# A change to a kernel

A Trainium2 kernel in raw Bass. Each change is traced through the code before it is run; then its result is given, and at the end why.

## The inputs

From the reference program:

~~~python
D_MODEL = 1024
BATCH = 1
SEQ = 256
DEPTH = 1
MEM_LEN = 256
NORM_EPS = 1e-6
SSD_HEAD_DIM = 64
SSD_HEADS = D_MODEL // SSD_HEAD_DIM
SSD_INNER = SSD_HEADS * SSD_HEAD_DIM
SSD_GROUPS = 4
SSD_HEADS_PER_GROUP = SSD_HEADS // SSD_GROUPS
SSD_STATE = 128
SSD_CONV = 4
SSD_CHUNK = 128
SSD_CONV_CH = SSD_INNER + 2 * SSD_GROUPS * SSD_STATE
FOX_HEAD_DIM = 128
FOX_HEADS = D_MODEL // FOX_HEAD_DIM
FOX_INNER = FOX_HEADS * FOX_HEAD_DIM
Q_BLOCK = 128
N_BRANCH = 2
IN_SPLITS = (SSD_INNER, SSD_CONV_CH, SSD_HEADS, FOX_INNER, FOX_INNER, FOX_INNER, FOX_HEADS, N_BRANCH * D_MODEL)
IN_COLS = sum(IN_SPLITS)
X_HEADS = 4
X_HEAD_DIM = D_MODEL // X_HEADS
N_EXPERTS = 32
TOP_K = 4
D_EXPERT = D_MODEL
SWIGLU_ALPHA = 1.702
SWIGLU_LIMIT = 7.0
EXPERT_BLOCK = 128
kernel_name = 'hybrid_ssd_fox_moe_layer'
~~~

The reference program's inputs, by name, type and shape:

~~~text
x: float32 [1, 256, 1024]
mem: float32 [1, 256, 1024]
norm_mix_g: float32 [1, 1024]
w_in: float32 [1, 1024, 8216]
conv_w: float32 [1, 4, 2048]
conv_b: float32 [1, 2048]
dt_bias: float32 [1, 16]
a_log: float32 [1, 16]
d_skip: float32 [1, 16]
ssd_norm_g: float32 [1, 1024]
w_ssd_branch: float32 [1, 1024, 1024]
b_forget: float32 [1, 8]
w_fox_branch: float32 [1, 1024, 1024]
b_gates: float32 [1, 2, 1024]
w_out: float32 [1, 1024, 1024]
norm_cross_g: float32 [1, 1024]
norm_mem_g: float32 [1, 1024]
w_cross_q: float32 [1, 1024, 1024]
w_cross_kv: float32 [1, 1024, 2048]
w_cross_o: float32 [1, 1024, 1024]
norm_ffn_g: float32 [1, 1024]
w_router: float32 [1, 1024, 32]
b_router: float32 [1, 32]
w_expert_in: float32 [1, 32, 1024, 2048]
b_expert_in: float32 [1, 32, 2048]
w_expert_out: float32 [1, 32, 1024, 1024]
b_expert_out: float32 [1, 32, 1024]
norm_final_g: float32 [1024]
~~~

## The kernel

This version passes the check below. Parts that the changes do not touch are left out, as marked.

~~~python
from contextlib import ExitStack
import numpy as np
import concourse.bass as bass
from concourse import mybir
D = 1024
S = 256
P = 128
KT = D // P
TB = S // P
SSD_H, SSD_P = 16, 64
SSD_G = 4
FOX_H = 8
X_H, X_D = 4, 256
NE, TOPK = 32, 4
DE = 1024
SLOTS = 64
MAX_EXTRA = S // SLOTS - 1
MAX_ITEMS = NE + TOPK * S // SLOTS
NI = 64
EARLY = 5
EPS = 1e-6
LIMIT, ALPHA = 7.0, 1.702
NO_SLOT = 4096.0
MASKED = -1e30
FOX_SCALE = 128 ** -0.5
X_SCALE = X_D ** -0.5
C_Z, C_XBC, C_DT, C_Q, C_K, C_V, C_F, C_G = 0, 1024, 3072, 3088, 4112, 5136, 6160, 6168
def layer_program(nc, x, mem, norm_mix_g, w_in, conv_w, conv_b, dt_bias, a_log, d_skip, ssd_norm_g,
# ... lines 29 to 31 left out
    ALU = mybir.AluOpType
    ACT = mybir.ActivationFunctionType
    AX = mybir.AxisListType
    units = []
    def add(name, w, col0, *numbers):
        for n in numbers:
            units.append((name, n, w[:, col0 + 256 * n:col0 + 256 * (n + 1)]))
# ... lines 39 to 53 left out
    NU = len(units)
    ON_ACT = {"xbc", "z", "q", "gate", "cq"}
    BY_TOKEN = {"v", "cv"}
    def unit(name, n):
        return next(u for u, (a, b, _) in enumerate(units) if (a, b) == (name, n))
    def drained(u):
        act = units[u][0] in ON_ACT
        return act, sum((units[v][0] in ON_ACT) == act for v in range(u + 1))
    SPLIT = {"u": 0, "yssd": 4, "merged": 8, "mu": 12, "u2": 16}
    SSD_FILL = {}
    for h_, n_ in zip((0, 1, 3, 4, 5, 7, 8, 9, 11, 12, 13, 15), range(12)):
        SSD_FILL[h_] = (("q", "k", "v")[n_ // 4], n_ % 4)
    PJ = 3
    with ExitStack() as ctx:
        def sb(name, shape, dt=f32):
            return ctx.enter_context(nc.sbuf_tensor(name, shape, dt))
        def sem(name):
            return ctx.enter_context(nc.semaphore(name))
        PAGE = 2048
        arena = sb("arena", [P, 24 * PAGE])
        arena_at = nc.sbuf_base - 4 * 24 * PAGE
        def page(n, count=PAGE, at=0):
            return arena[:, n * PAGE + at:n * PAGE + at + count]
        def tiles(ap, n):
            return ap.rearrange("p (c t) -> p c t", c=n)
        def rounded(name, first, shape):
            return nc.alloc_sbuf_tensor_at(name, shape, f32r, offset=arena_at + 4 * PAGE * first)
        xin = tiles(page(0), TB)
        memin = tiles(page(1), TB)
        xb = tiles(page(2, 16 * 260), 16)
        cbm = tiles(page(4, 1536, 64), SSD_G)
        PT = page(4, 384, 64)
        xc = tiles(page(5, 2 * PAGE), 16)
# ... lines 87 to 106 left out
        A_, B_, C_ = splits["A"], splits["B"], splits["C"]
        muT = tiles(page(20), KT)
        sq = tiles(page(21), KT)
        xtok = tiles(page(21), TB)
        uT = tiles(page(22), KT)
        hT = tiles(page(23), KT)
        b2 = page(23, 1024)
        def w_at(at, n):
            return page(12, n, at)
        xgs, xgT, glu, sig, lin, actT, ys = (w_at(512 * j, 512) for j in range(7))
        sgT, sg = w_at(3584, 256), w_at(3840, 256)
        b1 = page(22)
        outsb = tiles(page(1), TB)
        late = sb("late", [P, PAGE])
        fmask = late[:, 0:384]
        c_g = late[:, 384:512]
        acT = late[0:24, 512:768]
        wdf = late[:, 768:960].rearrange("p (k n) -> p k n", k=KT)
        prow = late[:, 1024:1152]
        prow2 = late[0:16, 1152:1280]
        raw, sp, af = (tiles(late[:, at:at + 48], TB) for at in (1280, 1328, 1376))
        dt = tiles(late[:, 1424:1456], TB)
        alog, dall = late[:, 1456:1472], late[:, 1472:1488]
        OUTSIDE = [late[:, :], page(18), page(19), page(16), page(17), page(14), page(15)]
        XN = len(OUTSIDE)
        gfin = late[:, 0:D]
        ident = sb("ident", [P, P])
        tri = sb("tri", [P, 384])
# ... lines 135 to 137 left out
        prm = sb("prm", [P, 144])
        bdf = sb("bdf", [P, 24])
# ... lines 140 to 142 left out
        actok = sb("actok", [P, TB, 24])
# ... lines 144 to 156 left out
        def table(n, rows=P):
            at = [next(table_at) for _ in range(n)][0]
            return page(20, 64 * n, at)[0:rows, :]
        def by_block(ap):
            return ap.rearrange("p (b n) -> p b n", b=TB)
# ... lines 162 to 175 left out
        ps = ctx.enter_context(nc.psum_tensor("ps", [P, 8, 512], f32))
        CW, CB, G_MIX, G_CROSS, G_MEM, G_FFN, G_SSD, B_GATE = 0, 64, 80, 88, 96, 104, 112, 120
        ld_x, ld_mem, ld_prm, ld_small = sem("ld_x"), sem("ld_mem"), sem("ld_prm"), sem("ld_small")
# ... lines 179 to 182 left out
        act_drained, dve_drained = sem("act_drained"), sem("dve_drained")
        consts, ld_skip, dsk_ready = sem("consts"), sem("ld_skip"), sem("dsk_ready")
        pool_chain, dve_chain, act_chain = sem("pool_chain"), sem("dve_chain"), sem("act_chain")
        prm_psum, prm_ready = sem("prm_psum"), sem("prm_ready")
        tr_psum, tr_copied, tr_squared = sem("tr_psum"), sem("tr_copied"), sem("tr_squared")
        squared = sem("squared")
        ms_psum, ms_root, st_ready, ms_rows, normed, normed_tiles = (sem("ms_psum"), sem("ms_root"), sem("st_ready"),
                                                       sem("ms_rows"), sem("normed"), sem("normed_tiles"))
        df_psum, df_raw, df_soft, df_ready = sem("df_psum"), sem("df_raw"), sem("df_soft"), sem("df_ready")
        cum_psum, cum_ready = sem("cum_psum"), sem("cum_ready")
        conved, xc_ready = sem("conved"), sem("xc_ready")
        xdt_psum, xdt_ready = sem("xdt_psum"), sem("xdt_ready")
        cb_psum, cb_ready = sem("cb_psum"), sem("cb_ready")
        sb_psum, s_diff, s_exp, s_mt, sy_psum = (sem("sb_psum"), sem("s_diff"), sem("s_exp"),
                                                 sem("s_mt"), sem("sy_psum"))
        y_read, gated, gsq = sem("y_read"), sem("gated"), sem("gsq")
        gms_psum, g_root, gst_ready, g_rows, y_normed = (sem("gms_psum"), sem("g_root"), sem("gst_ready"),
# ... lines 200 to 236 left out
        def e_chunk(expert, s):
            if s < 8:
                return w_ein[0, expert, s * P:(s + 1) * P, :]
            t = s - 8
            return w_eout[0, expert, 2 * t * P:2 * (t + 1) * P, :].rearrange("(c p) n -> p c n", p=P)
        def e_slot(s, outside=False):
            ap = OUTSIDE[s] if outside and s < XN else page(s)
            return ap if s < 8 else ap.rearrange("p (c n) -> p c n", c=2)
        block = ctx.enter_context(nc.Block())
        @block.sync
        def _(sp_):
            sp_.dma_start(xin, x[0].rearrange("(b p) d -> p b d", p=P)).then_inc(ld_x, 16)
            for at, src in ((CW, conv_w[0].rearrange("k (c p) -> (k c) p", p=P)),
                            (CB, conv_b[0].rearrange("(c p) -> c p", p=P)),
# ... lines 251 to 257 left out
            def load(u):
                if u >= 2:
                    sp_.wait_ge(w_lo_ready, 2 * (u - 1))
                sp_.dma_start(raw_w[u % 2], units[u][2].rearrange("(k p) n -> p k n", p=P)).then_inc(w_loaded[u % 2], 16)
            def chunk(item, s):
                if item == 1 and s < XN:
                    sp_.dma_start(e_slot(s, True), e_chunk(1, s)).then_inc(x_loaded[s], 16)
                else:
                    sp_.dma_start(e_slot(s), e_chunk(item, s)).then_inc(e_loaded[s], 16)
# ... lines 267 to 297 left out
            def first_chunks(i, outside):
                for s in range(XN):
                    sp_.wait_ge(e_used, 12 * i + (s + 2))
                    sp_.dma_start(e_slot(s, outside), e_chunk(i + 2, s)).then_inc((x_loaded if outside else e_loaded)[s], 16)
            def last_chunks(i):
                for s in range(XN, 12):
                    sp_.wait_ge(e_used, 12 * i + (s + 2))
                    sp_.dma_start(e_slot(s), e_chunk(i + 1, s)).then_inc(e_loaded[s], 16)
# ... lines 306 to 333 left out
            def link(ins):
                done[0] += 1
                ins.then_inc(pool_chain, 1)
                pool.wait_ge(pool_chain, done[0])
# ... lines 338 to 401 left out
        def _(pe):
            mm = nc.tensor.matmul
            idn = ident[:, :]
            def transposes(src, n):
                for j in range(4):
                    if n:
                        pe.wait_ge(tr_copied, 4 * (n - 1) + j + 1)
                    for c in (2 * j, 2 * j + 1):
                        for tb in range(TB):
                            at = (c % 2) * S + tb * P
                            last = nc.tensor.transpose(ps[:, 4 + j, at:at + P], src[:, tb, c * P:(c + 1) * P], idn)
                    last.then_inc(tr_psum, 1)
            def mean_squares(squares, count):
                for tb in range(TB):
                    for c in range(KT):
                        if tb == 0 and c % 2 == 0:
                            pe.wait_ge(squares, count + c // 2 + 1)
                        last = mm(ps[:, 3, 508 + tb:509 + tb], sq[:, c, tb * P:(tb + 1) * P], c_d[:, 0:1],
                                  start=(c == 0), stop=(c == KT - 1))
                last.then_inc(ms_psum, 1)
            def inverse_rows(n):
                pe.wait_ge(st_ready, n + 1)
                for tb in range(TB):
                    last = mm(ps[:, 3, tb * P:(tb + 1) * P], st[:, tb:tb + 1].to_broadcast([P, P]), idn,
                              start=True, stop=True)
                last.then_inc(ms_rows, 1)
            def project(name, n, act, ready=None):
                u = unit(name, n)
                a_hi, a_lo = act
                if u >= PJ:
                    on_act, count = drained(u - PJ)
                    pe.wait_ge(act_drained if on_act else dve_drained, count)
                def tile_ready(k):
                    if ready and k % ready[2] == 0:
                        pe.wait_ge(ready[0], ready[1] + k // ready[2] + 1)
                for j in range(2):
                    o = ps[:, u % PJ, j * 256:(j + 1) * 256]
                    if name in BY_TOKEN:
                        pe.wait_ge(w_lo_ready, 2 * u + 2)
                        slots, rows = slice(2 * (u % 2), 2 * (u % 2) + 2), slice(j * P, (j + 1) * P)
                        for k in range(KT):
                            wh, wl = w_hi[:, slots, k, :], w_lo[:, slots, k, :]
                            mm(o, a_hi[:, k, rows], wh, start=(k == 0), stop=False)
                            mm(o, a_hi[:, k, rows], wl, start=False, stop=False)
                            last = mm(o, a_lo[:, k, rows], wh, start=False, stop=(k == KT - 1))
                    else:
                        pe.wait_ge(w_lo_ready, 2 * u + j + 1)
                        s = (2 * u + j) % 4
                        for k in range(KT):
                            if j == 0:
                                tile_ready(k)
                            mm(o, w_hi[:, s, k, :], a_hi[:, k, :], start=(k == 0), stop=False)
                            mm(o, w_hi[:, s, k, :], a_lo[:, k, :], start=False, stop=False)
                            last = mm(o, w_lo[:, s, k, :], a_hi[:, k, :], start=False, stop=(k == KT - 1))
                        if j == 0:
                            last.then_inc(w_done, 1)
                last.then_inc(w_done, 2 if name in BY_TOKEN else 1)
            pe.wait_ge(consts, 2)
            pe.wait_ge(ld_prm, 16 * 8)
            nc.tensor.transpose(ps[:, 3, 0:120], prow[0:120, :], ident[0:120, 0:120])
            nc.tensor.transpose(ps[:, 3, 120:136], prow2[:, :], ident[0:16, 0:16]).then_inc(prm_psum, 1)
            pe.wait_ge(ld_x, 16)
            transposes(xin, 0)
            pe.wait_ge(prm_ready, 1)
            mean_squares(tr_squared, 0)
            pe.wait_ge(ld_mem, 16)
            transposes(memin, 1)
            inverse_rows(0)
            project("xbc", 0, A_, (a_lo_ready, SPLIT["u"], 2))
            for n in range(1, 4):
                project("xbc", n, A_)
            pe.wait_ge(normed, 1)
            mean_squares(tr_squared, 4)
            project("xbc", 4, A_)
            inverse_rows(1)
            for n in range(5, 8):
                project("xbc", n, A_)
            pe.wait_ge(ld_small, 16 * 7)
            pe.wait_ge(normed, 2)
            for tb in range(TB):
                for k in range(KT):
                    last = mm(ps[:, 3, 32 * tb:32 * tb + 24], uT[:, k, tb * P:(tb + 1) * P], wdf[:, k, :],
                              start=(k == 0), stop=(k == KT - 1))
            last.then_inc(df_psum, 1)
            for n in range(4):
                project("z", n, A_)
            pe.wait_ge(consts, 11)
            pe.wait_ge(df_ready, 1)
            mm(ps[:, 3, 64:88], tri[:, 0:P], af[:, 0, :], start=True, stop=True)
            mm(ps[:, 3, 96:120], tri[:, P:2 * P], af[:, 0, :], start=True, stop=False)
            mm(ps[:, 3, 96:120], tri[:, 0:P], af[:, 1, :], start=False, stop=True)
            mm(ps[0:24, 3, 256:512], af[:, 0, :], tri[:, 0:S], start=True, stop=False)
            mm(ps[0:24, 3, 256 + P:512], af[:, 1, :], tri[:, 0:P], start=False, stop=True).then_inc(cum_psum, 1)
            pe.wait_ge(tr_copied, 8)
            for j in range(4):
                tb, half = j // 2, j % 2
                pe.wait_ge(xc_ready, 4 * (half + 1))
                for c in range(4):
                    last = nc.tensor.transpose(ps[:, 4 + j, c * P:(c + 1) * P],
                                               xc[:, 4 * half + c, tb * P:(tb + 1) * P], idn)
                last.then_inc(xdt_psum, 1)
            pe.wait_ge(xc_ready, 16)
            for g in range(SSD_G):
                pe.wait_ge(xdt_ready, g + 1)
                mm(ps[:, 4 + g, 0:S], xc[:, 8 + g, 0:P], xc[:, 12 + g, :], start=True, stop=True)
                mm(ps[:, 4 + g, S:384], xc[:, 8 + g, P:S], xc[:, 12 + g, P:S], start=True, stop=True).then_inc(cb_psum, 1)
            pe.wait_ge(cum_ready, 2)
            def running_sum(bank, r):
                return mm(ps[:, bank, 0:S], ident[0:24, r:r + 1].to_broadcast([24, P]), acT[0:24, :],
                          start=True, stop=True)
            for h in range(SSD_H + 2):
                if h < SSD_H:
                    if h < 2:
# ... lines 515 to 532 left out
            def scores(h):
                if h >= 1:
                    pe.wait_ge(f_score, 4 * h)
                running_sum(4, SSD_H + h)
                mm(ps[:, 6 + h % 2, 0:P], qT[:, h, 0:P], kT[:, h, 0:P], start=True, stop=True)
                mm(ps[:, 6 + h % 2, P:384], qT[:, h, P:S], kT[:, h, :], start=True, stop=True).then_inc(f_psum, 1)
# ... lines 539 to 541 left out
            pe.wait_ge(dve_drained, count)
            pe.wait_ge(act_drained, drained(unit("q", 3))[1])
            scores(0)
            project("gate", 0, A_)
# ... lines 546 to 632 left out
            def logits(n):
                for c in (2 * n, 2 * n + 1):
                    last = mm(ps[0:NE, 0, 0:S], wrt[:, c, :], hT[:, c, :], start=(c == 0), stop=(c == KT - 1))
                return last
            def pair_squares(n):
                pe.wait_ge(squared, 4 + n + 1)
                for c in (2 * n, 2 * n + 1):
                    for tb in range(TB):
                        last = mm(ps[:, 3, 508 + tb:509 + tb], sq[:, c, tb * P:(tb + 1) * P], c_d[:, 0:1],
                                  start=(c == 0 and tb == 0), stop=(c == KT - 1), skip_group_check=True)
                return last
            def by_token(c):
                for tb in range(TB):
                    last = mm(ps[:, 4 + 2 * tb + c // 4, (c % 4) * P:(c % 4 + 1) * P],
                              hT[:, c, tb * P:(tb + 1) * P], idn, start=(c % 4 == 0), stop=False,
                              skip_group_check=True)
                    if c % 4 == 3:
                        last.then_inc(tok_psum, 1)
            def pair(n):
                pe.wait_ge(dve_drained, drained(unit("co", n))[1])
                if n == 1:
                    pe.wait_ge(wrt_ready, 1)
                    logits(0)
                if n >= 1:
                    logits(n)
                pair_squares(n)
                by_token(2 * n)
                by_token(2 * n + 1)
# ... lines 661 to 705 left out
            def gather(i1):
                pe.wait_ge(sel_ready, 2 * i1)
                for tb in range(TB):
                    for half in range(2):
                        last = mm(ps[64 * half:64 * (half + 1), 2, :], sel[:, 64 * tb:64 * (tb + 1)],
                                  xtok[:, tb, 512 * half:512 * (half + 1)], start=(tb == 0), stop=(tb == TB - 1))
                last.then_inc(xg_psum, 1)
            def gathered_transposes(i1):
                pe.wait_ge(xg_copied, i1)
                for m in range(4):
                    last = nc.tensor.transpose(ps[:, 2, m * P:(m + 1) * P], xgs[:, m * P:(m + 1) * P], idn)
                last.then_inc(xgt_psum, 1)
            def scatter(each=None):
                for tb in range(TB):
                    for half in range(2):
                        rows = slice(64 * half, 64 * (half + 1))
                        last = mm(ps[:, 4 + 2 * tb + half, :], sgT[rows, tb * P:(tb + 1) * P], ys[rows, :],
                                  start=False, stop=bool(each), skip_group_check=True)
                    if each:
                        last.then_inc(each, 1)
                return last
# ... lines 727 to 733 left out
            def item(i, outside, loads):
# ... lines 735 to 767 left out
                for s in range(8, 12):
                    pe.wait_ge(e_loaded[s], 16 * i + 16)
                    for c in range(2):
                        k = 2 * (s - 8) + c
                        for half in range(2):
                            last = mm(ps[64 * half:64 * (half + 1), 3, :], at_cols[:, k % 4, k // 4, :],
                                      e_slot(s)[:, c, 512 * half:512 * (half + 1)],
                                      start=(k == 0), stop=(k == 7))
                    last.then_inc(e_used if s < 11 else y_psum, 1)
            item(0, False, 16)
            pe.wait_ge(ld_b2, 16)
# ... lines 779 to 791 left out
        def _(act):
            A = nc.scalar.activation
            done = [0]
            def link(ins):
                done[0] += 1
                ins.then_inc(act_chain, 1)
                act.wait_ge(act_chain, done[0])
            def squares(n, src):
                for j in range(4):
                    act.wait_ge(tr_copied, 4 * n + j + 1)
                    A(sq[:, 2 * j:2 * j + 2, :], src[:, 2 * j:2 * j + 2, :], ACT.Square).then_inc(tr_squared, 1)
            def root(n):
                act.wait_ge(ms_psum, n + 1)
                if n:
                    act.wait_ge(st_ready, n)
                    act.wait_ge(ms_rows, n)
                A(st[:, :], ps[:, 3, 508:508 + TB], ACT.Sqrt, bias=eps[:, :]).then_inc(ms_root, 1)
            def split_weights(u):
                if u == NU:
                    return
                act.wait_ge(w_loaded[u % 2], 16 * (u // 2 + 1))
                for j in range(2):
                    p = 2 * u + j
                    if p >= 4:
                        act.wait_ge(w_done, p - 3)
                    A(w_hi[:, p % 4, :, :], raw_w[u % 2][:, :, j * P:(j + 1) * P], ACT.Copy).then_inc(w_hi_ready, 1)
            def split_act(name, src, dst, ready, count, step):
                for j in range(4):
                    act.wait_ge(ready, count + step * (j + 1))
                    A(dst[0][:, 2 * j:2 * j + 2, :], src[:, 2 * j:2 * j + 2, :], ACT.Copy).then_inc(a_hi_ready, 1)
            def step(name, n):
                u = unit(name, n)
                split_weights(u + 1)
                if name not in ON_ACT:
                    return
                act.wait_ge(w_done, 2 * u + 2)
                bank = ps[:, u % PJ, :]
                two = bank.rearrange("p (a b) -> p a b", a=2)
                if name == "xbc":
                    ins = A(xb[:, 2 * n:2 * n + 2, 4:4 + S], two, ACT.Copy)
                elif name == "z":
                    ins = A(zs[:, 2 * n:2 * n + 2, :], two, ACT.Silu)
                elif name == "q":
                    ins = A(qT[:, 2 * n:2 * n + 2, :], two, ACT.Copy, scale=FOX_SCALE)
                elif name == "cq":
                    ins = A(qx[:, 2 * n:2 * n + 2, :], two, ACT.Copy, scale=X_SCALE)
                else:
                    for j in range(2):
                        c = 2 * n + j
                        ins = A(gate[:, c, :], bank[:, j * S:(j + 1) * S], ACT.Identity,
                                bias=prm[:, B_GATE + c:B_GATE + c + 1])
                ins.then_inc(act_drained, 1)
            act.wait_ge(consts, 3)
            squares(0, hT)
            split_weights(0)
            root(0)
            act.wait_ge(ms_psum, 1)
            split_act("u", uT, A_, normed_tiles, 0, 1)
            squares(1, muT)
            act.wait_ge(consts, 12)
            for n in range(4):
                step("xbc", n)
            root(1)
            for n in range(4, 8):
                step("xbc", n)
            for c in range(16):
                act.wait_ge(conved, c + 1)
                A(xc[:, c, :], xc[:, c, :], ACT.Silu, bias=prm[:, CB + c:CB + c + 1]).then_inc(xc_ready, 1)
                if c % 4 == 3:
                    step("z", c // 4)
            act.wait_ge(df_raw, 1)
            link(A(sp[:, :, :], raw[:, :, :], ACT.Abs))
            link(A(sp[:, :, :], sp[:, :, :], ACT.Exp, scale=-1.0))
            A(alog[:, :], alog[:, :], ACT.Exp).then_inc(df_soft, 1)
            A(sp[:, :, :], sp[:, :, :], ACT.Ln, bias=1.0).then_inc(df_soft, 1)
            for h in range(SSD_H + 3):
                if h < SSD_H:
                    act.wait_ge(s_diff, 2 * h + 2)
                    A(dm[h % 3], dm[h % 3], ACT.Exp).then_inc(s_exp, 1)
                if h in SSD_FILL:
                    step(*SSD_FILL[h])
                if h >= 3 and h % 2 == 1:
# ... lines 874 to 876 left out
            def exps(h):
                act.wait_ge(f_score, 4 * h + 4)
                t = ft[h % 2]
                A(t[:, 0:P], t[:, 0:P], ACT.Exp, bias=mx[:, h % 2, 0:1], accum_out=rsum[:, h % 2, 0:1]).then_inc(f_exp, 1)
                A(t[:, P:384], t[:, P:384], ACT.Exp, bias=mx[:, h % 2, 1:2], accum_out=rsum[:, h % 2, 1:2]).then_inc(f_exp, 1)
            exps(0)
            step("gate", 0)
            act.wait_ge(gms_psum, 1)
            A(gst[:, :, :], ps[:, 5, 0:TB * SSD_G].rearrange("p (a b) -> p a b", a=TB), ACT.Sqrt, bias=eps[:, :]).then_inc(g_root, 1)
            step("gate", 1)
            for h in range(1, FOX_H + 1):
# ... lines 888 to 893 left out
                if y >= 1:
                    act.wait_ge(fo_psum, y)
                A(PT, ps[:, 3, 0:384], ACT.Copy).then_inc(pt_copied, 1)
                if 1 < h < FOX_H:
                    exps(h)
# ... lines 899 to 901 left out
                if y == 0:
                    act.wait_ge(a_lo_ready, SPLIT["yssd"] + 4)
                A(C_[0][:, y, :], ps[:, 5, 0:S], ACT.Copy).then_inc(yf_hi, 1)
            act.wait_ge(act_drained, drained(unit("gate", 7))[1])
            A(gate[:, :, :], gate[:, :, :], ACT.Sigmoid).then_inc(gate_sig, 1)
            for n in range(4):
                step("ssd", n)
            act.wait_ge(w_done, 2 * unit("ssd", 3) + 2)
            for n in range(4):
                step("fox", n)
                act.wait_ge(merge_made, n + 1)
                A(A_[0][:, 2 * n:2 * n + 2, :], merged[:, 2 * n:2 * n + 2, :], ACT.Copy).then_inc(a_hi_ready, 1)
            split_act("mu", muT, B_, normed, 2, 0)
            step("ck", 0)
            for n in range(4):
                step("out", n)
            def pair_square(name, n):
                act.wait_ge(dve_drained, drained(unit(name, n))[1])
                A(sq[:, 2 * n:2 * n + 2, :], hT[:, 2 * n:2 * n + 2, :], ACT.Square).then_inc(squared, 1)
            for n in range(4):
                pair_square("out", n)
# ... lines 923 to 954 left out
            def tokens(tb):
                for half in range(2):
                    act.wait_ge(tok_psum, 2 * half + 2)
                    A(xtok[:, tb, 512 * half:512 * (half + 1)], ps[:, 4 + 2 * tb + half, :], ACT.Copy,
                      scale=st[:, tb:tb + 1]).then_inc(tok_ready, 1)
# ... lines 960 to 969 left out
            def gathered_copy(i1):
                act.wait_ge(xg_psum, i1)
                A(xgs, ps[:, 2, :], ACT.Copy).then_inc(xg_copied, 1)
# ... lines 973 to 975 left out
            with act.Fori(0, n_items) as i:
# ... lines 977 to 981 left out
                act.wait_ge(at_psum, i + 1)
                A(actT, ps[:, 0, :], ACT.Copy).then_inc(at_ready, 1)
                act.wait_ge(y_psum, i + 1)
                A(ys, ps[:, 3, :], ACT.Copy).then_inc(y_ready, 1)
            for tb in range(TB):
                act.wait_ge(acc_done, tb + 1)
                A(outsb[:, tb, :], ps[:, 4 + 2 * tb:6 + 2 * tb, :].rearrange("p a b -> p (a b)"), ACT.Square,
                  accum_out=smal[:, tb, 2:3]).then_inc(f_sq, 1)
                act.wait_ge(f_sq, tb + 1)
                A(smal[:, tb, 3:4], smal[:, tb, 2:3], ACT.Sqrt, scale=1.0 / D, bias=eps[:, :]).then_inc(f_root, 1)
        @block.vector
        def _(dve):
            V_ = nc.vector
            done = [0]
            def link(ins):
                done[0] += 1
                ins.then_inc(dve_chain, 1)
                dve.wait_ge(dve_chain, done[0])
            def inverse(n):
                dve.wait_ge(ms_root, n + 1)
                V_.reciprocal(st[:, :], st[:, :]).then_inc(st_ready, 1)
            def split_act(name, src, dst, j):
                dve.wait_ge(a_hi_ready, SPLIT[name] + j + 1)
                pair = slice(2 * j, 2 * j + 2)
                V_.tensor_tensor(dst[1][:, pair, :], src[:, pair, :], dst[0][:, pair, :].bitcast(f32),
                                 ALU.subtract).then_inc(a_lo_ready, 1)
            def apply_norm(n, src, dst, gain, name=None, pair=None):
                dve.wait_ge(ms_rows, n + 1)
                for c in range(KT):
                    ins = V_.scalar_tensor_tensor(out=dst[:, c, :], in0=src[:, c, :],
                                                  scalar=prm[:, gain + c:gain + c + 1], in1=ps[:, 3, 0:S],
                                                  op0=ALU.mult, op1=ALU.mult)
                    if name and c % 2 == 1 and c < KT - 1:
                        ins.then_inc(normed_tiles, 1)
                        if c >= 3:
                            split_act(name, dst, pair, c // 2 - 1)
                ins.then_inc(normed, 1)
                if name:
                    dve.wait_ge(normed, n + 1)
                    V_.engine_nop().then_inc(normed_tiles, 1)
                    split_act(name, dst, pair, 2)
                    split_act(name, dst, pair, 3)
            def copies(n, dst):
                for j in range(4):
                    dve.wait_ge(tr_psum, 4 * n + j + 1)
                    V_.tensor_copy(dst[:, 2 * j:2 * j + 2, :].rearrange("p a b -> p (a b)"), ps[:, 4 + j, :]).then_inc(tr_copied, 1)
            def split_weights(u):
                if u == NU:
                    return
                for j in range(2):
                    p = 2 * u + j
                    dve.wait_ge(w_hi_ready, p + 1)
                    V_.tensor_tensor(w_lo[:, p % 4, :, :], raw_w[u % 2][:, :, j * P:(j + 1) * P],
                                     w_hi[:, p % 4, :, :].bitcast(f32), ALU.subtract).then_inc(w_lo_ready, 1)
            def step(name, n):
                u = unit(name, n)
                split_weights(u + 1)
                if name in ON_ACT:
                    return
                dve.wait_ge(w_done, 2 * u + 2)
                bank = ps[:, u % PJ, :]
                two = bank.rearrange("p (a b) -> p a b", a=2)
                pair = slice(2 * n, 2 * n + 2)
                if name == "k":
                    ins = V_.tensor_copy(kT[:, pair, :], two)
                elif name == "ck":
                    ins = V_.tensor_copy(kxT[:, pair, :], two)
                elif name == "v":
                    ins = V_.tensor_copy(V[:, :, 256 * n:256 * (n + 1)], two)
                elif name == "cv":
                    ins = V_.tensor_copy(Vx[:, :, 256 * n:256 * (n + 1)], two)
                elif name == "ssd":
                    ins = V_.tensor_tensor(merged[:, pair, :], two, gate[:, pair, :], ALU.mult)
                elif name == "fox":
                    link(V_.tensor_tensor(mtmp[:, pair, :], two, gate[:, 8 + 2 * n:10 + 2 * n, :], ALU.mult))
                    ins = V_.tensor_tensor(merged[:, pair, :], merged[:, pair, :], mtmp[:, pair, :], ALU.add)
                else:
                    ins = V_.tensor_tensor(hT[:, pair, :], hT[:, pair, :], two, ALU.add)
                ins.then_inc(dve_drained, 1)
                if name == "fox":
                    dve.wait_ge(dve_drained, drained(u)[1])
                    V_.engine_nop().then_inc(merge_made, 1)
            dve.wait_ge(prm_psum, 1)
            V_.tensor_copy(prm[:, 0:136], ps[:, 3, 0:136]).then_inc(prm_ready, 1)
            dve.wait_ge(prm_ready, 1)
            copies(0, hT)
            dve.wait_ge(tr_copied, 4)
            split_weights(0)
            inverse(0)
            copies(1, muT)
            apply_norm(0, hT, uT, G_MIX, "u", A_)
            for n in range(2):
                step("xbc", n)
            for q in range(4):
                dve.wait_ge(act_drained, 2 * q + 2)
                for tap in range(4):
                    for c in range(4 * q, 4 * q + 4):
                        src = xb[:, c, 1 + tap:1 + tap + S]
                        w = prm[:, CW + 16 * tap + c:CW + 16 * tap + c + 1]
                        if tap == 0:
                            ins = V_.tensor_scalar(xc[:, c, :], src, w, None, ALU.mult)
                        else:
                            dve.wait_ge(dve_chain, done[0] - 3)
                            ins = V_.scalar_tensor_tensor(out=xc[:, c, :], in0=src, scalar=w, in1=xc[:, c, :],
                                                          op0=ALU.mult, op1=ALU.add)
                        if tap < 3:
                            ins.then_inc(dve_chain, 1)
                            done[0] += 1
                        else:
                            ins.then_inc(conved, 1)
                            if c < 4 * q + 3:
                                dve.wait_ge(dve_chain, done[0])
                if q == 1:
                    inverse(1)
                if q < 3:
                    for n in (2 * q + 2, 2 * q + 3):
                        step("xbc", n)
                if q == 2:
                    apply_norm(1, muT, muT, G_MEM)
            for n in range(4):
                step("z", n)
            dve.wait_ge(df_psum, 1)
            for tb in range(TB):
                last = V_.tensor_tensor(raw[:, tb, :], ps[:, 3, 32 * tb:32 * tb + 24], bdf[:, :], ALU.add)
            last.then_inc(df_raw, 1)
            dve.wait_ge(df_raw, 1)
            dve.wait_ge(df_soft, 2)
            link(V_.scalar_tensor_tensor(out=dt[:, :, :], in0=raw[:, :, 0:16], scalar=0.0, in1=sp[:, :, 0:16],
                                         op0=ALU.max, op1=ALU.add))
            for tb in range(TB):
                V_.scalar_tensor_tensor(out=af[:, tb, 0:16], in0=dt[:, tb, :], scalar=-1.0, in1=alog[:, :],
                                        op0=ALU.mult, op1=ALU.mult)
            V_.scalar_tensor_tensor(out=af[:, :, 16:24], in0=raw[:, :, 16:24], scalar=0.0, in1=sp[:, :, 16:24],
                                    op0=ALU.min, op1=ALU.subtract).then_inc(df_ready, 1)
            dve.wait_ge(cum_psum, 1)
            V_.tensor_copy(actok[:, :, :], ps[:, 3, 64:128].rearrange("p (a b) -> p a b", a=2)[:, :, 0:24]).then_inc(cum_ready, 1)
            V_.tensor_copy(acT[:, :], ps[0:24, 3, 256:512]).then_inc(cum_ready, 1)
            for j in range(4):
                tb, half = j // 2, j % 2
                dve.wait_ge(xdt_psum, j + 1)
                V_.tensor_tensor(xdt[:, tb, 512 * half:512 * (half + 1)].rearrange("p (h e) -> p h e", e=64),
                                 ps[:, 4 + j, :].rearrange("p (h e) -> p h e", e=64),
                                 dt[:, tb, 8 * half:8 * half + 8].unsqueeze(2).to_broadcast([P, 8, 64]),
                                 ALU.mult).then_inc(xdt_ready, 1)
            for g in range(SSD_G):
                dve.wait_ge(cb_psum, g + 1)
                V_.tensor_tensor(cbm[:, g, :], ps[:, 4 + g, 0:384], tri[:, :], ALU.mult).then_inc(cb_ready, 1)
            dve.wait_ge(cum_ready, 2)
            dve.wait_ge(dsk_ready, 2)
            for h in range(SSD_H + 3):
                if h < SSD_H:
                    dve.wait_ge(sb_psum, h + 1)
                    if h >= 3:
                        dve.wait_ge(sy_psum, h - 2)
# ... lines 1136 to 1165 left out
            def sums_inverse(h):
                dve.wait_ge(f_exp, 2 * h + 2)
                V_.reciprocal(rinv[:, h % 2, :], rsum[:, h % 2, :]).then_inc(f_rinv, 1)
# ... lines 1169 to 1288 left out
            def selection(i, i1):
                for tb in range(TB):
                    V_.tensor_scalar(sel[:, 64 * tb:64 * (tb + 1)], islot[:, 0, :], ipos[:, tb, bass.ds(i, 1)], None,
                                     ALU.is_equal).then_inc(sel_ready, 1)
            def bias_row(i):
                V_.tensor_copy(selb[0:NE, :], pe1[:, bass.ds(i, 1)].to_broadcast([NE, SLOTS])).then_inc(selb_ready, 1)
            def gathered_columns(i1):
                dve.wait_ge(xgt_psum, i1)
                V_.tensor_tensor(xgT.rearrange("p (m a j) -> p m a j", m=4, a=2),
                                 ps[:, 2, :].rearrange("p (m a j) -> p m a j", m=4, a=2),
                                 prm[:, G_FFN:G_FFN + KT].rearrange("p (a m) -> p m a", a=2).unsqueeze(3).to_broadcast([P, 4, 2, SLOTS]),
                                 ALU.mult).then_inc(xgt_ready, 1)
# ... lines 1301 to 1332 left out
INPUTS = ["x", "mem", "norm_mix_g", "w_in", "conv_w", "conv_b", "dt_bias", "a_log", "d_skip", "ssd_norm_g",
# ... lines 1334 to 1336 left out
def kernel(**inputs):
# ... lines 1338 to 1341 left out
    for name in INPUTS:
        a = np.ascontiguousarray(inputs[name])
        arrays[f"in_{name}"] = a
        args.append(nc.dram_tensor(f"in_{name}", a.shape, mybir.dt.from_np(a.dtype), kind="ExternalInput").ap())
    args.append(nc.dram_tensor("out_h", (1, S, D), mybir.dt.float32, kind="ExternalOutput").ap())
# ... lines 1347 to 1350 left out
~~~

## The check

Each version is built for the chip and then run in the instruction-level simulator with its race detector on. The run must end, and the outputs must be finite and agree with the reference within bounds. A version can fail by a data race, a semaphore race, a deadlock, NaN or inf, wrong values, a read of memory that it has not written, or a refusal by the build. The simulator fills memory that was never written with NaN and refuses most reads of bytes that still belong to an earlier tile.

## Change 1, to the kernel above

~~~diff
--- before.py
+++ after.py
@@ -121,6 +121,7 @@
         fmask = late[:, 0:384]
         c_g = late[:, 384:512]
         acT = late[0:24, 512:768]
+        dfT = late[0:24, 1536:1792]
         wdf = late[:, 768:960].rearrange("p (k n) -> p k n", k=KT)
         prow = late[:, 1024:1152]
         prow2 = late[0:16, 1152:1280]
@@ -190,7 +191,8 @@
                                                        sem("ms_rows"), sem("normed"), sem("normed_tiles"))
         df_psum, df_raw, df_soft, df_ready = sem("df_psum"), sem("df_raw"), sem("df_soft"), sem("df_ready")
         cum_psum, cum_ready = sem("cum_psum"), sem("cum_ready")
-        conved, xc_ready = sem("conved"), sem("xc_ready")
+        conv_begun, conved, xc_ready = sem("conv_begun"), sem("conved"), sem("xc_ready")
+        dft_psum, dft_ready = sem("dft_psum"), sem("dft_ready")
         xdt_psum, xdt_ready = sem("xdt_psum"), sem("xdt_ready")
         cb_psum, cb_ready = sem("cb_psum"), sem("cb_ready")
         sb_psum, s_diff, s_exp, s_mt, sy_psum = (sem("sb_psum"), sem("s_diff"), sem("s_exp"),
@@ -457,11 +459,11 @@
                             last.then_inc(w_done, 1)
                 last.then_inc(w_done, 2 if name in BY_TOKEN else 1)
             pe.wait_ge(consts, 2)
+            pe.wait_ge(ld_x, 16)
+            transposes(xin, 0)
             pe.wait_ge(ld_prm, 16 * 8)
             nc.tensor.transpose(ps[:, 3, 0:120], prow[0:120, :], ident[0:120, 0:120])
             nc.tensor.transpose(ps[:, 3, 120:136], prow2[:, :], ident[0:16, 0:16]).then_inc(prm_psum, 1)
-            pe.wait_ge(ld_x, 16)
-            transposes(xin, 0)
             pe.wait_ge(prm_ready, 1)
             mean_squares(tr_squared, 0)
             pe.wait_ge(ld_mem, 16)
@@ -477,22 +479,18 @@
             for n in range(5, 8):
                 project("xbc", n, A_)
             pe.wait_ge(ld_small, 16 * 7)
-            pe.wait_ge(normed, 2)
-            for tb in range(TB):
-                for k in range(KT):
-                    last = mm(ps[:, 3, 32 * tb:32 * tb + 24], uT[:, k, tb * P:(tb + 1) * P], wdf[:, k, :],
-                              start=(k == 0), stop=(k == KT - 1))
+            pe.wait_ge(normed, 1)
+            pe.wait_ge(tr_copied, 8)
+            for k in range(KT):
+                last = mm(ps[0:24, 4, 0:S], wdf[:, k, :], uT[:, k, :], start=(k == 0), stop=(k == KT - 1))
+            last.then_inc(dft_psum, 1)
+            project("z", 0, A_)
+            pe.wait_ge(dft_ready, 1)
+            for tb in range(TB):
+                last = nc.tensor.transpose(ps[:, 5, 32 * tb:32 * tb + 24], dfT[:, tb * P:(tb + 1) * P], ident[0:24, 0:24])
             last.then_inc(df_psum, 1)
-            for n in range(4):
-                project("z", n, A_)
-            pe.wait_ge(consts, 11)
-            pe.wait_ge(df_ready, 1)
-            mm(ps[:, 3, 64:88], tri[:, 0:P], af[:, 0, :], start=True, stop=True)
-            mm(ps[:, 3, 96:120], tri[:, P:2 * P], af[:, 0, :], start=True, stop=False)
-            mm(ps[:, 3, 96:120], tri[:, 0:P], af[:, 1, :], start=False, stop=True)
-            mm(ps[0:24, 3, 256:512], af[:, 0, :], tri[:, 0:S], start=True, stop=False)
-            mm(ps[0:24, 3, 256 + P:512], af[:, 1, :], tri[:, 0:P], start=False, stop=True).then_inc(cum_psum, 1)
-            pe.wait_ge(tr_copied, 8)
+            project("z", 1, A_)
+            pe.wait_ge(df_raw, 1)
             for j in range(4):
                 tb, half = j // 2, j % 2
                 pe.wait_ge(xc_ready, 4 * (half + 1))
@@ -500,11 +498,21 @@
                     last = nc.tensor.transpose(ps[:, 4 + j, c * P:(c + 1) * P],
                                                xc[:, 4 * half + c, tb * P:(tb + 1) * P], idn)
                 last.then_inc(xdt_psum, 1)
+            project("z", 2, A_)
+            pe.wait_ge(consts, 11)
+            pe.wait_ge(df_ready, 1)
+            pe.wait_ge(normed, 2)
+            mm(ps[:, 3, 64:88], tri[:, 0:P], af[:, 0, :], start=True, stop=True)
+            mm(ps[:, 3, 96:120], tri[:, P:2 * P], af[:, 0, :], start=True, stop=False)
+            mm(ps[:, 3, 96:120], tri[:, 0:P], af[:, 1, :], start=False, stop=True)
+            mm(ps[0:24, 3, 256:512], af[:, 0, :], tri[:, 0:S], start=True, stop=False)
+            mm(ps[0:24, 3, 256 + P:512], af[:, 1, :], tri[:, 0:P], start=False, stop=True).then_inc(cum_psum, 1)
             pe.wait_ge(xc_ready, 16)
             for g in range(SSD_G):
                 pe.wait_ge(xdt_ready, g + 1)
                 mm(ps[:, 4 + g, 0:S], xc[:, 8 + g, 0:P], xc[:, 12 + g, :], start=True, stop=True)
                 mm(ps[:, 4 + g, S:384], xc[:, 8 + g, P:S], xc[:, 12 + g, P:S], start=True, stop=True).then_inc(cb_psum, 1)
+            project("z", 3, A_)
             pe.wait_ge(cum_ready, 2)
             def running_sum(bank, r):
                 return mm(ps[:, bank, 0:S], ident[0:24, r:r + 1].to_broadcast([24, P]), acT[0:24, :],
@@ -819,9 +827,15 @@
                 for j in range(4):
                     act.wait_ge(ready, count + step * (j + 1))
                     A(dst[0][:, 2 * j:2 * j + 2, :], src[:, 2 * j:2 * j + 2, :], ACT.Copy).then_inc(a_hi_ready, 1)
+            def silu(n):
+                for c in (2 * n, 2 * n + 1):
+                    act.wait_ge(conved, c + 1)
+                    A(xc[:, c, :], xc[:, c, :], ACT.Silu, bias=prm[:, CB + c:CB + c + 1]).then_inc(xc_ready, 1)
             def step(name, n):
+                split_weights(unit(name, n) + 1)
+                drain(name, n)
+            def drain(name, n):
                 u = unit(name, n)
-                split_weights(u + 1)
                 if name not in ON_ACT:
                     return
                 act.wait_ge(w_done, 2 * u + 2)
@@ -847,23 +861,31 @@
             root(0)
             act.wait_ge(ms_psum, 1)
             split_act("u", uT, A_, normed_tiles, 0, 1)
-            squares(1, muT)
             act.wait_ge(consts, 12)
-            for n in range(4):
+            for n in range(8):
                 step("xbc", n)
-            root(1)
-            for n in range(4, 8):
-                step("xbc", n)
-            for c in range(16):
-                act.wait_ge(conved, c + 1)
-                A(xc[:, c, :], xc[:, c, :], ACT.Silu, bias=prm[:, CB + c:CB + c + 1]).then_inc(xc_ready, 1)
-                if c % 4 == 3:
-                    step("z", c // 4)
+                if n == 1:
+                    squares(1, muT)
+                if n == 3:
+                    root(1)
+                act.wait_ge(act_drained, n + 1)
+                for c in (2 * n, 2 * n + 1):
+                    A(xc[:, c, :], xb[:, c, 1:1 + S], ACT.Copy, scale=prm[:, CW + c:CW + c + 1]).then_inc(conv_begun, 1)
+                if n >= 2:
+                    silu(n - 2)
+            split_weights(unit("z", 1))
+            silu(6)
+            silu(7)
+            drain("z", 0)
+            split_weights(unit("z", 2))
             act.wait_ge(df_raw, 1)
             link(A(sp[:, :, :], raw[:, :, :], ACT.Abs))
             link(A(sp[:, :, :], sp[:, :, :], ACT.Exp, scale=-1.0))
             A(alog[:, :], alog[:, :], ACT.Exp).then_inc(df_soft, 1)
             A(sp[:, :, :], sp[:, :, :], ACT.Ln, bias=1.0).then_inc(df_soft, 1)
+            drain("z", 1)
+            step("z", 2)
+            step("z", 3)
             for h in range(SSD_H + 3):
                 if h < SSD_H:
                     act.wait_ge(s_diff, 2 * h + 2)
@@ -1034,8 +1056,10 @@
                     V_.tensor_tensor(w_lo[:, p % 4, :, :], raw_w[u % 2][:, :, j * P:(j + 1) * P],
                                      w_hi[:, p % 4, :, :].bitcast(f32), ALU.subtract).then_inc(w_lo_ready, 1)
             def step(name, n):
+                split_weights(unit(name, n) + 1)
+                drain(name, n)
+            def drain(name, n):
                 u = unit(name, n)
-                split_weights(u + 1)
                 if name in ON_ACT:
                     return
                 dve.wait_ge(w_done, 2 * u + 2)
@@ -1061,50 +1085,49 @@
                 if name == "fox":
                     dve.wait_ge(dve_drained, drained(u)[1])
                     V_.engine_nop().then_inc(merge_made, 1)
+            copies(0, hT)
             dve.wait_ge(prm_psum, 1)
             V_.tensor_copy(prm[:, 0:136], ps[:, 3, 0:136]).then_inc(prm_ready, 1)
             dve.wait_ge(prm_ready, 1)
-            copies(0, hT)
             dve.wait_ge(tr_copied, 4)
             split_weights(0)
             inverse(0)
-            copies(1, muT)
             apply_norm(0, hT, uT, G_MIX, "u", A_)
-            for n in range(2):
-                step("xbc", n)
-            for q in range(4):
-                dve.wait_ge(act_drained, 2 * q + 2)
-                for tap in range(4):
-                    for c in range(4 * q, 4 * q + 4):
-                        src = xb[:, c, 1 + tap:1 + tap + S]
-                        w = prm[:, CW + 16 * tap + c:CW + 16 * tap + c + 1]
-                        if tap == 0:
-                            ins = V_.tensor_scalar(xc[:, c, :], src, w, None, ALU.mult)
+            def conv(n):
+                pair = (2 * n, 2 * n + 1)
+                for tap in range(1, 4):
+                    for c in pair:
+                        if tap == 1:
+                            dve.wait_ge(conv_begun, c + 1)
                         else:
-                            dve.wait_ge(dve_chain, done[0] - 3)
-                            ins = V_.scalar_tensor_tensor(out=xc[:, c, :], in0=src, scalar=w, in1=xc[:, c, :],
-                                                          op0=ALU.mult, op1=ALU.add)
+                            dve.wait_ge(dve_chain, done[0] - 1 if tap == 2 or c == pair[0] else done[0])
+                        ins = V_.scalar_tensor_tensor(out=xc[:, c, :], in0=xb[:, c, 1 + tap:1 + tap + S],
+                                                      scalar=prm[:, CW + 16 * tap + c:CW + 16 * tap + c + 1],
+                                                      in1=xc[:, c, :], op0=ALU.mult, op1=ALU.add)
                         if tap < 3:
                             ins.then_inc(dve_chain, 1)
                             done[0] += 1
                         else:
                             ins.then_inc(conved, 1)
-                            if c < 4 * q + 3:
-                                dve.wait_ge(dve_chain, done[0])
-                if q == 1:
+            for n in range(8):
+                if n == 4:
                     inverse(1)
-                if q < 3:
-                    for n in (2 * q + 2, 2 * q + 3):
-                        step("xbc", n)
-                if q == 2:
-                    apply_norm(1, muT, muT, G_MEM)
-            for n in range(4):
-                step("z", n)
+                step("xbc", n)
+                if n == 0:
+                    copies(1, muT)
+                else:
+                    conv(n - 1)
+            step("z", 0)
+            conv(7)
+            dve.wait_ge(dft_psum, 1)
+            V_.tensor_copy(dfT, ps[0:24, 4, 0:S]).then_inc(dft_ready, 1)
+            apply_norm(1, muT, muT, G_MEM)
             dve.wait_ge(df_psum, 1)
             for tb in range(TB):
-                last = V_.tensor_tensor(raw[:, tb, :], ps[:, 3, 32 * tb:32 * tb + 24], bdf[:, :], ALU.add)
+                last = V_.tensor_tensor(raw[:, tb, :], ps[:, 5, 32 * tb:32 * tb + 24], bdf[:, :], ALU.add)
             last.then_inc(df_raw, 1)
             dve.wait_ge(df_raw, 1)
+            step("z", 1)
             dve.wait_ge(df_soft, 2)
             link(V_.scalar_tensor_tensor(out=dt[:, :, :], in0=raw[:, :, 0:16], scalar=0.0, in1=sp[:, :, 0:16],
                                          op0=ALU.max, op1=ALU.add))
@@ -1113,9 +1136,6 @@
                                         op0=ALU.mult, op1=ALU.mult)
             V_.scalar_tensor_tensor(out=af[:, :, 16:24], in0=raw[:, :, 16:24], scalar=0.0, in1=sp[:, :, 16:24],
                                     op0=ALU.min, op1=ALU.subtract).then_inc(df_ready, 1)
-            dve.wait_ge(cum_psum, 1)
-            V_.tensor_copy(actok[:, :, :], ps[:, 3, 64:128].rearrange("p (a b) -> p a b", a=2)[:, :, 0:24]).then_inc(cum_ready, 1)
-            V_.tensor_copy(acT[:, :], ps[0:24, 3, 256:512]).then_inc(cum_ready, 1)
             for j in range(4):
                 tb, half = j // 2, j % 2
                 dve.wait_ge(xdt_psum, j + 1)
@@ -1123,9 +1143,14 @@
                                  ps[:, 4 + j, :].rearrange("p (h e) -> p h e", e=64),
                                  dt[:, tb, 8 * half:8 * half + 8].unsqueeze(2).to_broadcast([P, 8, 64]),
                                  ALU.mult).then_inc(xdt_ready, 1)
+            step("z", 2)
+            dve.wait_ge(cum_psum, 1)
+            V_.tensor_copy(actok[:, :, :], ps[:, 3, 64:128].rearrange("p (a b) -> p a b", a=2)[:, :, 0:24]).then_inc(cum_ready, 1)
+            V_.tensor_copy(acT, ps[0:24, 3, 256:512]).then_inc(cum_ready, 1)
             for g in range(SSD_G):
                 dve.wait_ge(cb_psum, g + 1)
                 V_.tensor_tensor(cbm[:, g, :], ps[:, 4 + g, 0:384], tri[:, :], ALU.mult).then_inc(cb_ready, 1)
+            step("z", 3)
             dve.wait_ge(cum_ready, 2)
             dve.wait_ge(dsk_ready, 2)
             for h in range(SSD_H + 3):
~~~

### Trace

1. Hunks in order.
- `dfT = late[0:24, 1536:1792]`: new view in `late`.
- New semaphores `conv_begun`, `dft_psum`, `dft_ready`.
- PE: `transposes(xin, 0)` goes ahead of the parameter transposes (banks 4–7, bank 3).
- PE: the dt/f projection becomes `wdf` stationary into `ps[0:24, 4, 0:S]`, then two transposes into bank 5; z0–z3 are interleaved; cumulative sums (bank 3) move later.
- ACT: `silu`, `drain` split from `step`; tap 0 of the conv moves here; `squares(1)` and `root(1)` move into the loop; z drains move.
- DVE: `copies(0)` before `prm`, `copies(1)` after xbc 0, `conv(n)` in pairs, `apply_norm(1)` after `dfT`, `actok`/`acT` copies later, z steps spread.

2. Start-up. PE now emits tr_psum 1..4, then waits `ld_prm` and emits prm_psum. DVE runs `copies(0, hT)` then waits `prm_psum`: the same order on both sides, so no cycle. `mean_squares(tr_squared, 0)` writes bank 3 only after `prm_ready` 1, so the `prm` read of bank 3 is finished. The memin transposes wait tr_copied 1..4, already given.

3. Can the delayed `copies(1, muT)` stall anyone? DVE reaches it after `step("xbc", 0)`, which needs w_hi_ready 4. ACT gives that at its own `step("xbc", 0)`, with p=2,3 not waiting on `w_done`. ACT's `squares(1, muT)` at n=1 then waits tr_copied 5..8. PE's `inverse_rows(0)` and xbc 0–3 do not themselves wait for tr_copied 8, and PE issues the memin transposes ahead of them. `sq` is rewritten only after ACT's `ms_psum` 1, so the first mean-square reads are over.

4. The second norm. PE after xbc 3 waits normed 1 and tr_squared 5..8 (given at ACT n=1), then ms_psum 2. ACT `root(1)` at n=3 comes after draining xbc 3, whose project precedes the mean squares on PE. It waits ms_psum 2, st_ready 1, ms_rows 1. DVE `inverse(1)` at n=4 waits ms_root 2, and unit 4's low weights came from DVE step xbc 3, so PE can run xbc 4 and then `inverse_rows(1)`. No cycle, and bank 3 is idle while ACT reads it.

5. Tap 0 on ACT: `A(xc[:, c, :], xb[:, c, 1:1 + S], ACT.Copy, scale=prm[...])`. An activation takes a [128,1] scale as a pointer operand; the Trainium skill states this under what an ACTIVATE computes. The `xb` body comes from the drain, closed by `act.wait_ge(act_drained, n + 1)`; padding columns 1..3 by the retained `act.wait_ge(consts, 12)`. `prm` is ordered through PE's prm_ready wait and then w_done. The copy's result is weight times src, matching the old `ALU.mult`.

6. `conv` counts with chain start d. Tap 1: c0 → d+1, c1 → d+2, each waiting conv_begun c+1 (1 and 2 for n=0; 15 and 16 for n=7). Tap 2 c0 waits done−1 = d+1; it makes d+3. Tap 2 c1 waits done−1 = d+2; it makes d+4. Tap 3 c0 waits done−1 = d+3; tap 3 c1 waits done = d+4. Each wait covers exactly the previous tap of its own column, and all producers are one engine. The next pair touches other columns. The pair ends with the chain at its full count, so the later `link` on `dt` starts clean.

7. Could `silu` wait on a conv that waits on ACT? At ACT n, `silu(n - 2)` needs conved 2n−2. DVE runs `conv(n-2)` in its iteration n−1, after `split_weights(n)`, whose high parts ACT made at step n−1. n=2: conved 2, from DVE iteration 1. n=7: conved 12, iteration 6. Tail: ACT splits unit 9 before `silu(6)`, so DVE's `step("z", 0)` passes and `conv(7)` gives conved 16. xc_ready keeps its column order.

8. Bank 4 for `dfT`. PE waits `tr_copied` 8, so the memin copies from banks 4–7 are finished. Shapes: wdf [128,24], uT [128,256], output [24,256] in one bank. `uT` is covered by normed 1, `wdf` by `ld_small`. DVE copies bank 4 into `dfT` before PE's `dft_ready` 1. Each transpose takes [24,128] to [128,24] with `ident[0:24, 0:24]`, into bank 5 at 0 and 32; DVE reads those columns. The math equals the old product.

9. Are banks 4 and 5 free for the xdt transposes? PE waits `df_raw` 1 after z1; the dfT copy finished before dft_ready, and df_raw covers both bank 5 reads. Banks 6 and 7 are covered by tr_copied 8.

10. Does a printed view overlap `dfT`? `acT` ends at 768, `wdf` at 960, `prow2` at 1280, `af` at 1424, `dt` at 1456, `dall` at 1488; `dfT` starts at 1536. Views in lines 87–106 and 162–175 are left out. The full-width use of `late` for expert chunks belongs to a later phase.

11. The z chain, u=8..11. z0: w_lo from xbc 7, bank 2, act_drained 6. z1: DVE step z0; ACT's unit 9 split needs w_done 16, which xbc 7 gives. ACT drains z0 at w_done 18, then splits unit 10 (needs 17, 18) before waiting df_raw. DVE after df_raw does `step("z", 1)`, so PE's z2 has weights. ACT emits df_soft before `drain("z", 1)`, so df_ready does not depend on z2. ACT's step z2 splits unit 11 (w_done 19, 20) and drains at 22. DVE's step z2 comes after the xdt products, whose transposes PE issues before z2. PE then does cum, cb and z3; DVE cum copies, cbm, step z3 (unit 12, ACT needs w_done 21, 22). No cycle.

12. Bank 3 for the sums: `pe.wait_ge(normed, 2)` was moved to just ahead of them, so `apply_norm(1)` has read bank 3. No other bank 3 write lies between `inverse_rows(1)` and there. The DVE reads after cum_psum precede cum_ready 2, which PE waits before the head loop.

13. `zs` ordering: z1–z3 now drain after df_soft, so df_soft no longer covers them. The head loop's `s_exp` increments come after step z3 on the strict-FIFO ACT queue, and a gating consumer follows heads' exponentials. The exact gating lines are left out; the printed order supports it.

14. `muT` in-place at `apply_norm(1)`: ACT's squares precede ms_root 2, then st_ready 2, then ms_rows 2, which DVE waits. Later users wait normed 2.

15. No fault was met. The riskiest new access is the reuse of banks 4 and 5 between memin, dfT and xdt, closed by `pe.wait_ge(tr_copied, 8)`, `dft_ready` and `df_raw`. Residual risk lies in left-out views and head-loop waits. The forecast is a pass.

Verdict before the run: it passes the check (chance of passing: 83 in 100).

### Result

The version passed the check.

## Why change 1 passed

A near version deadlocked:

~~~text
DeadlockException: Deadlock detected!
simulate(): machine quiescent with 56 timeline(s) still parked — deadlock:
  core 0 I-1035: parked on SemWait { wait: SyncWait { sync_type: semaphore, id: 107, ant_name: Some("w_lo_ready"), wait_mode: sem_ge_imm, wait_value: Some(3), wait_reg: None }, receive_overhead_ns: 29 }
  core 0 I-1052: parked on Devic
~~~

From that version to this one:

~~~diff
--- before.py
+++ after.py
@@ -862,8 +862,9 @@
             act.wait_ge(ms_psum, 1)
             split_act("u", uT, A_, normed_tiles, 0, 1)
-            squares(1, muT)
             act.wait_ge(consts, 12)
             for n in range(8):
                 step("xbc", n)
+                if n == 1:
+                    squares(1, muT)
                 if n == 3:
                     root(1)
~~~

The weakest place is the pair `copies(1, muT)` on DVE and `squares(1, muT)` on ACT. The change puts the copies after DVE's `step("xbc", 0)`, which splits unit 1 and so waits `w_hi_ready` 3 and 4. ACT produces those two counts inside its own `step("xbc", 0)`. The line that keeps this right is `if n == 1:` above `squares(1, muT)`: ACT has published the high weights of units 1 and 2 before it waits `tr_copied` 5.

The near version ran `squares(1, muT)` ahead of the loop. ACT waited there for `tr_copied` 5. DVE, which would give it, waited for `w_hi_ready` 3, and ACT gives that only after the squares. This is a cycle of two engines. PE finishes `project("xbc", 0, ...)` and stops at unit 1, where `pe.wait_ge(w_lo_ready, 2 * u + j + 1)` is 3. That matches the message's `w_lo_ready` with `wait_value: Some(3)`; the two parked waits behind it follow from the code, since the message is cut off.

The deciding rule comes from the code: a wait must not precede, on its own engine, the increment that its producer needs first.

The trace in hindsight. Step 3 decided it: it saw that DVE reaches the late copies after `w_hi_ready` 4, that ACT gives this in its own `step("xbc", 0)`, and that the squares wait at n=1. The counts in steps 6, 7 and 11 recount correctly.



Step 15 ranked the reuse of banks 4 and 5 as riskiest, while the near version broke at the place step 3 had closed. Step 5 rested on left-out lines for the padding of `xb`, step 10 for further views, step 13 for the gating reads of `zs`. The pass shows no fault from these in the simulator; a chip run is not run.

To carry over. When a producer is moved behind a weight step on one engine, check that the other engine's matching wait also comes after the increments that this weight step needs.
